# A change to a kernel

A Trainium2 kernel in raw Bass. Each change is traced through the code before it is run; then its result is given, and at the end why.

## The inputs

From the reference program:

~~~python
D_MODEL = 1024
BATCH = 1
SEQ = 256
DEPTH = 1
D_MIX = D_MODEL
D_CONV = D_MIX // 2
CONV_GROUPS = 8
D_GLA = D_MIX - D_CONV
GLA_HEADS = 4
HEAD_V = D_GLA // GLA_HEADS
HEAD_K = HEAD_V // 2
D_GLA_K = GLA_HEADS * HEAD_K
GATE_RANK = 16
GATE_NORMALIZER = 16.0
CHUNK = 64
D_FF = 2816
CONV_WIDTH = 3
EPS = 1e-6
SPLIT_SIZES = (D_CONV, D_CONV, D_CONV,
               D_GLA_K, D_GLA_K, D_GLA, D_GLA,
               GATE_RANK, GATE_RANK)
D_IN = sum(SPLIT_SIZES)
QBLK = 128
P_DIM = 256
MLA_HEADS = 8
Q_LORA = 256
KV_LORA = 128
NOPE_D = 64
ROPE_D = 32
V_D = 64
ROPE_THETA = 10000.0
ML_HEADS = 4
ML_HD = 128
ML_W = ML_HEADS * ML_HD
CONV_K = 4
MIX_W = MLA_HEADS * V_D + ML_W
IN_W = Q_LORA + KV_LORA + ROPE_D + ML_W + ML_W + ML_HEADS + ML_HEADS
N_GROUPS = 4
EXPERTS_PER_GROUP = 8
N_EXPERTS = N_GROUPS * EXPERTS_PER_GROUP
TOP_K = 2
D_EXPERT = 256
MOE_BLK = 128
_drawn_inputs = setup_inputs
def setup_inputs(seed=0):
    out = dict(first_inputs(seed))
    for name, value in second_inputs(seed + 1).items():
        if name != "x":
            out[name + "_2"] = value
    return out
def setup_inputs(seed=0):
    import zlib
    import numpy as np
    out = dict(_drawn_inputs(seed))
    spreads = {}
    factors = {'gate_bias_fwd': 2.871,
     'gate_bias_bwd': 2.804,
     'q_norm_g_2': 8.0,
     'kv_norm_g_2': 7.984,
     'conv_b_2': 3.882,
     'b_igate_2': 64.0,
     'mh_norm_g_2': 13.791,
     'ml_skip_2': 24.863,
     'b_router_group_2': 64.0,
     'b_router_expert_2': 42.057,
     'norm_ple_g_2': 64.0,
     'norm_ffn_g_2': 6.189}
    for name, (base, spread) in spreads.items():
        noise = np.random.default_rng([zlib.crc32(name.encode()), seed]).standard_normal(out[name].shape)
        drawn = base * np.exp(spread * noise) if base else spread * noise
        out[name] = jnp.asarray(drawn.astype(out[name].dtype))
    for name, factor in factors.items():
        out[name] = (out[name] * factor).astype(out[name].dtype)
    return out
~~~

## The kernel

This version passes the check below. Parts that the changes do not touch are left out, as marked.

~~~python
from contextlib import ExitStack
import numpy as np
import concourse.bass as bass
from concourse import mybir
F32 = mybir.dt.float32
F32R = mybir.dt.float32r
BF16 = mybir.dt.bfloat16
I32 = mybir.dt.int32
ALU = mybir.AluOpType
ACT = mybir.ActivationFunctionType
AX = mybir.AxisListType.X
P = 128
SEQ = 256
TB = SEQ // P
D = 1024
KD = D // P
# ... lines 17 to 47 left out
ROWS = (("norm_mix_pre", 8), ("norm_ffn_pre", 8), ("conv_a", 12), ("gate_bias_fwd", 2), ("gate_bias_bwd", 2),
        ("gla_head_norm", 1), ("norm_mix_g_2", 8), ("q_norm_g_2", 2), ("kv_norm_g_2", 1), ("conv_w_2", 16),
        ("conv_b_2", 4), ("mh_norm_g_2", 4), ("ml_skip_2", 4), ("norm_ffn_g_2", 8), ("norm_ple_g_2", 8))
def build(nc, a, out):
    with ExitStack() as ctx:
        sems = {}
        STEPS = {
            "pe_mix1": (("lr_done", 1), ("q_done", 1), ("pre_done", 2), ("k_done", 1), ("v_done", 2), ("gc_done", 2),
                        ("scores_done", 4), ("kot_done", 2), ("gv_done", 2), ("kv_done", 3), ("gb_done", 2),
                        ("o_done", 2), ("go_done", 2), ("onT_done", 2)),
# ... lines 58 to 79 stand in the diff
            base = 0
            for step, count in steps:
                shared[step] = (group, base)
                base += count
        def at(name, n):
            return n + shared[name][1] if name in shared else n
        def sig(name):
            name = shared[name][0] if name in shared else name
            if name not in sems:
                sems[name] = ctx.enter_context(nc.semaphore(name))
            return sems[name]
        def sb(name, shape, dt=F32):
            return ctx.enter_context(nc.sbuf_tensor(name, shape, dt))
        ps = ctx.enter_context(nc.psum_tensor("ps", [P, 8, 512], F32))
        x_tok = sb("x_tok", [P, TB, D])
# ... lines 95 to 97 left out
        hT = hh[:, TB * D:2 * TB * D].rearrange("p (k t) -> p k t", k=KD)
# ... lines 99 to 103 left out
        ident = sb("ident", [P, P])
        ones = sb("ones", [P, P])
# ... lines 106 to 110 left out
        stat = sb("stat", [P, 64])
# ... lines 112 to 115 left out
        arena = sb("arena", [P, NAR])
# ... lines 117 to 126 left out
        off = [0]
        def take(n):
            o = off[0]
            off[0] += n
            assert off[0] <= NAR, off
            return arena[:, o:o + n]
        def v3(t, a_):
            return t.rearrange("p (a b) -> p a b", a=a_)
# ... lines 135 to 151 left out
        off[0] += -off[0] % 8
        Q_IN = off[0]
# ... lines 154 to 161 left out
        wlr = v3(take(48 * KD), KD)
# ... lines 163 to 168 left out
        h1 = [v3(rounded("h1_high", junk_at, 0, 2 * D), KD), v3(rounded("h1_low", hh_at, 0, 2 * D), KD)]
        y1 = [v3(rounded("y1_high", arena_at, Q_IN, 2 * D), KD), v3(rounded("y1_low", hh_at, 2 * D, 2 * D), KD)]
        off[0] = 0
        iot = take(SEQ)
        ustrict = take(P)
        wr = v3(take(288), KD)
        brt = take(36)
# ... lines 176 to 179 left out
        off[0] += -off[0] % 8
        cwp = [take(12) for _ in range(2)]
        bns = v3(take(48), 8)
# ... lines 183 to 190 stand in the diff
        FRONT = NAR - 4 * UNIT
        assert off[0] <= FRONT
        off[0] = FRONT
        uact = [v3(take(512), 2) for _ in range(2)]
        gact = [v3(take(512), 2) for _ in range(2)]
        cgt = [v3(take(512), 2) for _ in range(2)]
        cvt = [v3(take(512), 2) for _ in range(2)]
        KEEP = off[0]
        assert (arena_at // 4 + KEEP) % 8 == 0
        w_up_hl = [v4(t, 4, KD) for t in split_pair("w_up", arena_at, KEEP, 4096)]
        uact_hl = [v4(t, 2, 2) for t in split_pair("uact", arena_at, KEEP + 8192, 1024)]
        hT_hl = [v3(t, KD) for t in split_pair("hT", W_at, 0, 2048)]
# ... lines 203 to 205 left out
        off[0] = KEEP
        csq = take(256)
        nmax, nmaxh, rsum = (v3(take(16), TB) for _ in range(3))
        off[0] += 208
# ... lines 210 to 220 left out
        assert off[0] <= KEEP + UNIT
        off[0] = KEEP + UNIT
# ... lines 223 to 226 left out
        assert off[0] <= KEEP + 2 * UNIT
        off[0] = KEEP + 2 * UNIT
# ... lines 229 to 232 left out
        assert off[0] <= NAR
        off[0] = FRONT
# ... lines 235 to 237 left out
        assert off[0] <= KEEP
# ... lines 239 to 249 left out
        ucol = stat[:, 52:60]
# ... lines 251 to 254 left out
        off[0] = ROUTE
        RK = v3(take(64), 2)
        WK = v3(take(64), 2)
        rint = take(16).bitcast(I32)
# ... lines 259 to 265 stand in the diff
        rgt = take(56)
        pT = v3(take(512), 2)
        assert off[0] <= PTOK
# ... lines 269 to 272 left out
        assert 768 <= ROUTE and TEMP + 512 <= off[0] - 512
        sg = arena[:, PTOK:PTOK + 256]
        aT = v3(arena[:, PTOK + 256:PTOK + 512], 2)
        SC = mask2[:].rearrange("p a t -> p (a t)")
        xg = v3(junk[:], KD)
        Yp = v3(gbc[:], 2)
# ... lines 279 to 336 left out
        def _(sp):
            for b in range(TB):
                sp.dma_start(x_tok[:, b, :], a["x"][0, b * P:(b + 1) * P, :]).then_inc(sig("x_landed"), 16)
# ... lines 340 to 368 left out
            sp.wait_ge(sig("x_ready"), 2)
            for dst, src in ((wr[:, :, 0:N_GRP], a["w_router_group_2"][0].rearrange("(k p) n -> p k n", p=P)),
                             (wr[:, :, N_GRP:36], a["w_router_expert_2"][0].rearrange("(k p) n -> p k n", p=P)),
                             (brt[:, 0:N_GRP], a["b_router_group_2"][0:1, :].broadcast_to([P, N_GRP])),
                             (brt[:, N_GRP:36], a["b_router_expert_2"][0:1, :].broadcast_to([P, N_EXP])),
# ... lines 374 to 376 left out
                             (ptok, a["p_2"][0, 0].rearrange("(b p) c -> p b c", p=P))):
# ... lines 378 to 393 left out
            def load_chunk(n):
                g, j = divmod(chunk_of(n), CPG)
                sp.dma_start(ring(n), w_moe[g, j]).then_inc(sig(f"ring{n % RING}_landed"), 16)
# ... lines 397 to 403 stand in the diff
            for n in range(RING, NITEM):
                g, j = divmod(n - RING, CPG)
                if j == 0:
# ... lines 407 to 427 left out
        def _(pool):
            pool.memset(ident[:], 0.0).then_inc(sig("cleared"), 1)
            pool.memset(ones[:], 1.0).then_inc(sig("cleared"), 1)
# ... lines 431 to 437 left out
            pool.affine_select(out=ident[:], in_=ident[:], compare_op=ALU.not_equal, fill=1.0, base=0,
# ... lines 439 to 449 left out
            pool.wait_ge(sig("x_ready"), 2)
            n = 0
            for t, v in ((sel4, 0.0), (cmask, 0.0), (ustrict, 1.0), (onesr[0:4], 1.0), (quarter[:, 0, :], 0.0), (quarter[:, 1, :], 0.25)):
# ... lines 453 to 463 left out
            pool.affine_select(out=sel4[0:4], in_=sel4[0:4], compare_op=ALU.not_equal, fill=-1.0, base=0,
                               pattern=[[-1, 4], [0, P]], channel_multiplier=1).then_inc(sig("const2"), 1)
            pool.wait_ge(sig("const2"), 1)
            pool.affine_select(out=cmask[:, 0:P], in_=cmask[:, 0:P], compare_op=ALU.is_ge, fill=NEG, base=0,
                               pattern=[[1, P]], channel_multiplier=-1).then_inc(sig("const2"), 1)
            pool.wait_ge(sig("const2"), 2)
# ... lines 470 to 475 stand in the diff
            pool.memset(vext[:, :, :, 128:129], 1.0).then_inc(sig("edges_ready"), 1)
            pool.memset(v2[:, :, :, VD:VD + 1], 1.0).then_inc(sig("edges_ready"), 1)
            pool.wait_ge(sig("edges_ready"), 3)
# ... lines 479 to 489 left out
                pool.wait_ge(sig("sel_built"), 6 + n)
            pool.tensor_copy(selr, selw).then_inc(sig("sel_built"), 1)
            pool.wait_ge(sig("sel_built"), 8)
# ... lines 493 to 498 stand in the diff
                count[0] += 1
                ins.then_inc(sig("act_chain"), 1)
                act.wait_ge(sig("act_chain"), count[0])
            act.dma_start(prow[0:NROW, :], a["rows"]).then_inc(sig("rows_landed"), 16)
            act.dma_start(frow3, a["conv_ffn"][0].rearrange("t (r c) -> r t c", c=P)).then_inc(sig("frow_landed"), 16)
            def norm(r, halves=range(TB)):
                for b in halves:
                    if r == 0:
                        act.wait_ge(sig("x_landed"), 32)
                    else:
                        act.wait_ge(sig("x_ready"), 2 * (r - 1) + b + 1)
                    link(act.activation(junk[:], x_tok[:, b, :], ACT.Square, scale=D ** -0.5,
                                        accum_out=stat[:, 4 * r + b:4 * r + b + 1]))
                    if r == 0 and b == 0:
                        act.wait_ge(sig("cleared"), 8)
                    act.activation(stat[:, 4 * r + 2 + b:4 * r + 3 + b], stat[:, 4 * r + b:4 * r + b + 1], ACT.Sqrt,
                                   bias=epsc[:]).then_inc(sig("std_ready"), 1)
            def hand_over(r, b):
                n = 2 * r + b
                for h in range(2):
# ... lines 519 to 522 left out
                    act.activation(junk[:, 512 * h:512 * h + 512], ps[:, 4 + 2 * b + h, :], ACT.Square, scale=D ** -0.5,
                                   accum_out=stat[:, 60 + h:61 + h]).then_inc(sig("ysq_ready"), 1)
                act.wait_ge(sig("yms_ready"), n + 1)
                act.activation(stat[:, 42 + 4 * r + b:43 + 4 * r + b], stat[:, 40 + 4 * r + b:41 + 4 * r + b], ACT.Sqrt)\
# ... lines 527 to 530 left out
                for h in range(2):
                    act.wait_ge(sig("xh_ready"), 2 * n + h + 1)
                    act.activation(junk[:, 512 * h:512 * h + 512], x_tok[:, b, 512 * h:512 * h + 512], ACT.Square, scale=D ** -0.5,
                                   accum_out=stat[:, 62 + h:63 + h]).then_inc(sig("xhsq_ready"), 1)
                act.wait_ge(sig("xms_ready"), n + 1)
                act.activation(stat[:, c + 2:c + 3], stat[:, c:c + 1], ACT.Sqrt).then_inc(sig("std_ready"), 1)
                act.wait_ge(sig("rstd_ready"), n + 1)
                act.mul(hn[:, b, 512:D], x_tok[:, b, 512:D], stat[:, c + 2:c + 3]).then_inc(sig("hn_half"), 1)
            def round_h(j):
                b, h = divmod(j, 2)
                act.wait_ge(sig("hT_ready"), 4 + j + 1)
                o = (slice(None), slice(4 * h, 4 * h + 4), slice(b * P, b * P + P))
                act.copy(hT_hl[0][o], hT[o]).then_inc(sig("hT_high"), 1)
# ... lines 544 to 546 left out
            for j in range(4):
                b, h = divmod(j, 2)
                act.wait_ge(sig("hT_ready"), j + 1)
                o = (slice(None), slice(4 * h, 4 * h + 4), slice(b * P, b * P + P))
                act.copy(h1[0][o], hT[o]).then_inc(sig("h1_high"), 1)
            def round_panel(n, chunks=range(4)):
# ... lines 553 to 555 left out
                for c in chunks:
                    act.copy(piece(panel_hl(n)[0], n, c), piece(panel(n), n, c)).then_inc(sig("dense_high"), 1)
            round_panel(0)
            act.wait_ge(sig("lr_done"), at("lr_done", 1))
            act.copy(lr[0:48], ps[0:48, 2, 0:SEQ]).then_inc(sig("lr_ready"), 1)
# ... lines 561 to 568 left out
            act.copy(kT, ps[:, 6, :]).then_inc(sig("k_ready"), 1)
            round_panel(2)
            for b in range(TB):
                act.wait_ge(sig("v_done"), at("v_done", b + 1))
                act.copy(v_tok[:, b, :], ps[:, (7, 2)[b], :]).then_inc(sig("v_ready"), 1)
# ... lines 574 to 580 left out
            for h in range(2):
                act.wait_ge(sig("gc_done"), at("gc_done", h + 1))
                act.copy(gcT[:, 2 * h:2 * h + 2, :], ps[:, 3 + h, :]).then_inc(sig("gc_ready"), 1)
            round_panel(4)
            for b in range(TB):
                act.wait_ge(sig("kot_done"), at("kot_done", b + 1))
                act.copy(kot[:, b], ps[:, b, :]).then_inc(sig("kot_ready"), 1)
            round_panel(5)
            for h in range(2):
                act.wait_ge(sig("gb_done"), at("gb_done", h + 1))
                act.copy(gbT[:, 2 * h:2 * h + 2, :], ps[:, 2 + h, :]).then_inc(sig("gb_ready"), 1)
# ... lines 592 to 595 left out
            act.copy(y1[0][:, 0:4, :], yT[:, 0:4, :]).then_inc(sig("y1_high"), 1)
            act.wait_ge(sig("oms_ready"), at("oms_ready", 1))
            act.activation(stat[:, 28:36], stat[:, 20:28], ACT.Sqrt, scale=1.0 / P, bias=epsc[:]).then_inc(sig("ostd_ready"), 1)
# ... lines 599 to 605 left out
            for b in range(TB):
                act.wait_ge(sig("yb_ready"), at("yb_ready", b + 1))
                o = (slice(None), slice(4, 8), slice(b * P, b * P + P))
                act.copy(y1[0][o], yT[o]).then_inc(sig("y1_high"), 1)
# ... lines 610 to 615 left out
            def split_up(p, q, h):
                act.wait_ge(sig(f"up_landed{q}"), h * 32 + 32)
                for c in range(4):
# ... lines 619 to 621 left out
                    act.copy(w_up_hl[0][:, c], U[q][:, :, g, i * P:(i + 1) * P]).then_inc(sig("up_high"), 1)
            def conv_mlp(p, q, h, more=True):
# ... lines 624 to 635 left out
                for i in range(2):
                    if not (isinstance(p, int) and p == 0):
                        act.wait_ge(sig("down_used"), p * 2 + i)
                    act.copy(w_dn_hl[0][:, i], DN[q][:, i]).then_inc(sig("down_high"), 1)
# ... lines 640 to 642 left out
                act.copy(uact_hl[0][:, q], uact[q]).then_inc(sig("uact_high"), 1)
            act.wait_ge(sig("x_ready"), 2)
# ... lines 645 to 654 left out
            for i in range(2):
                act.wait_ge(sig("up_used"), p * 4 + 2 * i + 1)
                act.copy(last_dn[0][i], DN[0][:, i]).then_inc(sig("down_high"), 1)
# ... lines 658 to 664 left out
                act.copy(uact_hl[0][:, 0, i], uact[0][:, i]).then_inc(sig("uact_high"), 1)
# ... lines 666 to 676 left out
            act.activation(stat[:, 48:52], stat[:, 48:52], ACT.Sqrt, bias=epsc[:]).then_inc(sig("cstd_ready"), 1)
# ... lines 678 to 680 left out
            for h in range(2):
                act.wait_ge(sig("xm_done"), at("xm_done", h + 1))
                act.copy(xmT[:, 2 * h:2 * h + 2, 3:259], v3(ps[:, 6 + h, :], 2)).then_inc(sig("xm_ready"), 1)
# ... lines 684 to 692 left out
            for hp in range(4):
                act.wait_ge(sig("ka_done"), at("ka_done", hp + 1))
                act.copy(kTa[0:64, 2 * hp:2 * hp + 2, :], v3(ps[0:64, 4 + hp, :], 2)).then_inc(sig("kn_ready"), 1)
            for b in range(TB):
                act.wait_ge(sig("v2_done"), at("v2_done", b + 1))
                act.copy(v2[:, b, :, 0:VD], v3(ps[:, b, :], A_HEADS)).then_inc(sig("v2_ready"), 1)
            for h in range(2):
                act.wait_ge(sig("mq_done"), at("mq_done", h + 1))
                act.copy(mqT[:, 2 * h:2 * h + 2, :], v3(ps[:, 2 + h, :], 2)).then_inc(sig("mq_ready"), 1)
# ... lines 702 to 709 left out
            for b in range(TB):
                act.wait_ge(sig("mv_done"), at("mv_done", b + 1))
                act.copy(vext[:, b, :, 0:128], v3(ps[:, 4 + b, :], 4)).then_inc(sig("mv_ready"), 1)
            act.wait_ge(sig("nt_done"), at("nt_done", 1))
            act.wait_ge(sig("sel_built"), 5)
            for r in (0, 64):
                act.copy(nm[r:r + A_HEADS], ps[r:r + A_HEADS, 7, 0:256]).then_inc(sig("nm_high"), 1)
            for h in range(M_HEADS):
                act.activation(xcT[:, h, :], xcT[:, h, :], ACT.Copy, scale=par_c("ml_skip_2", h)).then_inc(sig("skip_ready"), 1)
            for n, (kb, h, heads) in enumerate(ST):
                act.wait_ge(sig("st_done"), n + 1)
                act.activation((EA, EB)[kb][:, h:h + heads, :], v3(ps[:, n % 2, :], heads), ACT.Exp).then_inc(sig("e_ready"), 1)
            act.activation(small[:, 8:9], epsc[:], ACT.Sqrt).then_inc(sig("table_ready"), 1)
            for b in range(TB):
                act.wait_ge(sig("oT_done"), at("oT_done", b + 1))
# ... lines 725 to 730 stand in the diff
            act.wait_ge(sig("msub_ready"), at("msub_ready", 1))
            act.activation(sm[4], sm[4], ACT.Exp).then_inc(sig("rt_exp"), 1)
            act.wait_ge(sig("rounds_ready"), 1)
            for name in ("sc_ready", "sg_ready", "ypa_ready", "ypb_ready", "aT_ready"):
                act.sem_inc(sig(name), 1)
            def act_step(n):
# ... lines 737 to 739 left out
                act.copy(SC, ps[:, 0, 0:256]).then_inc(sig("sc_ready"), 1)
                act.wait_ge(sig("at_done"), n + 2)
                act.copy(aT, v3(ps[:, 3, 0:256], 2)).then_inc(sig("aT_ready"), 1)
                act.wait_ge(sig("downw_used"), n * DNC + 2 * DNC)
                act.copy(Yp[:, 1, :], ps[:, 2, :]).then_inc(sig("ypb_ready"), 1)
                act.copy(Yp[:, 0, :], ps[:, 3, :]).then_inc(sig("ypa_ready"), 1)
# ... lines 746 to 755 left out
            for b in range(TB):
                act.wait_ge(sig("rple_ready"), b + 1)
                for half in range(2):
                    act.wait_ge(sig("pg_done"), 2 * b + half + 1)
                    act.activation(sgate[:, b, 512 * half:512 * half + 512], ps[:, 4 + 2 * b + half, :],
                                   ACT.Sigmoid, scale=stat[:, 18 + b:19 + b]).then_inc(sig("sgate_ready"), 1)
# ... lines 762 to 771 left out
        def _(dve):
            def link(ins, count=[0]):
                count[0] += 1
                ins.then_inc(sig("dve_chain"), 1)
                dve.wait_ge(sig("dve_chain"), count[0])
# ... lines 777 to 782 left out
            def norm(r, gain):
# ... lines 784 to 789 left out
                for j in range(4):
                    b, h = divmod(j, 2)
                    dve.wait_ge(sig("hT_done"), 4 * r + j + 1)
                    dve.tensor_tensor(hT[:, 4 * h:4 * h + 4, b * P:(b + 1) * P],
                                      ps[:, h, :].rearrange("p (k t) -> p k t", k=4),
                                      par_c(gain, 4 * h, 4).unsqueeze(2).broadcast_to([P, 4, P]),
                                      ALU.mult).then_inc(sig("hT_ready"), 1)
            def turn_out(r, gain, j):
# ... lines 798 to 800 left out
                dve.tensor_tensor(hT[:, 4 * h:4 * h + 4, b * P:(b + 1) * P], v3(ps[:, bank, :], 4),
                                  par_c(gain, 4 * h, 4).unsqueeze(2).broadcast_to([P, 4, P]), ALU.mult).then_inc(sig("hT_ready"), 1)
            def hand_over(r, gain):
                dve.wait_ge(sig("gbc_landed"), 16 * (r + 1))
                for b in range(TB):
# ... lines 806 to 822 left out
                    for h in range(2):
                        o = (slice(None), b, slice(512 * h, 512 * h + 512))
                        dve.scalar_tensor_tensor(x_tok[o], hn[o], ry, x_tok[o], ALU.mult, ALU.add).then_inc(sig("xh_ready"), 1)
                    dve.wait_ge(sig("xh_ready"), 2 * n + 2)
                    dve.sem_inc(sig("x_ready"), 1)
# ... lines 828 to 834 left out
                    dve.reciprocal(stat[:, c + 2:c + 3], stat[:, c + 2:c + 3]).then_inc(sig("rstd_ready"), 1)
# ... lines 836 to 840 left out
            def lower_h(j):
# ... lines 842 to 844 left out
                dve.tensor_tensor(hT_hl[1][o], hT[o], hT_hl[0][o].bitcast(F32), ALU.subtract).then_inc(sig("hT_low"), 1)
            norm(0, "norm_mix_pre")
            for j in range(4):
# ... lines 848 to 850 left out
                dve.tensor_tensor(h1[1][o], hT[o], h1[0][o].bitcast(F32), ALU.subtract).then_inc(sig("h1_low"), 1)
# ... lines 852 to 877 left out
            dve.sem_inc(sig("rest_ready"), 1)
# ... lines 879 to 903 left out
            for k in range(3):
# ... lines 905 to 916 left out
                dve.sem_inc(sig("S_ready"), 1)
# ... lines 918 to 935 left out
            dve.tensor_reduce(stat[:, 20:28], v3(osq.rearrange("p a t -> p (a t)"), 8), AX, ALU.add).then_inc(sig("oms_ready"), 1)
# ... lines 937 to 995 left out
            dve.sem_inc(sig("tap_done"), 1)
            dve.sem_inc(sig("uact_ready"), 1)
# ... lines 998 to 1029 left out
            dve.wait_ge(sig("const2"), 3)
# ... lines 1031 to 1045 left out
            dve.sem_inc(sig("ang_ready"), 1)
# ... lines 1047 to 1116 left out
            dve.sem_inc(sig("warg_all"), 1)
# ... lines 1118 to 1175 left out
            dve.sem_inc(sig("mvar_ready"), 1)
            dve.wait_ge(sig("mstd_ready"), 1)
            link(dve.reciprocal(mstd, mstd))
            for b in range(TB):
                for h in range(M_HEADS):
                    v = hmt[:, b, h * P:(h + 1) * P]
                    dve.tensor_scalar(v, v, mmv[:, 2 * h + b, 0:1], mstd[:, 2 * h + b:2 * h + b + 1],
                                      ALU.subtract, ALU.mult).then_inc(sig("hmn_ready"), 1)
            dve.wait_ge(sig("skip_ready"), at("skip_ready", 4))
            for b in range(TB):
                dve.wait_ge(sig("hmT_done"), at("hmT_done", b + 1))
                y = hT[:, 4:8, b * P:(b + 1) * P]
                link(dve.tensor_tensor(y, v3(ps[:, 2 + b, :], 4),
# ... lines 1189 to 1217 stand in the diff
            def wide(t, n):
                return t.unsqueeze(2).broadcast_to([P, 2, n])
            def first_max(vals, top, hot, io, n):
                link(dve.tensor_reduce(top, vals, AX, ALU.max))
                link(dve.tensor_tensor(hot, vals, wide(top, n), ALU.is_equal))
# ... lines 1223 to 1230 stand in the diff
            em = e32[0]
            link(dve.tensor_tensor(em.rearrange("p b (g e) -> p b g e", g=N_GRP),
                                   el_.rearrange("p b (g e) -> p b g e", g=N_GRP),
                                   g4[2].unsqueeze(3).broadcast_to([P, 2, N_GRP, EPG]), ALU.add))
# ... lines 1235 to 1254 stand in the diff
                                   marks.unsqueeze(1).broadcast_to([P, NGRP8, MAXR - 1]), ALU.is_gt))
            link(dve.tensor_reduce(rtab[:, 0:8], v3(rgt, 8), AX, ALU.add))
# ... lines 1257 to 1264 stand in the diff
            def dve_step(n, g, r):
                e0 = COLS * g
                rank = RK[:, :, e0:e0 + COLS].unsqueeze(3).broadcast_to([P, 2, COLS, CAP])
                wt = WK[:, :, e0:e0 + COLS].unsqueeze(3).broadcast_to([P, 2, COLS, CAP])
                slots = iot[:, bass.ds(r * CAP, CAP)].unsqueeze(1).unsqueeze(1).broadcast_to([P, 2, COLS, CAP])
                hot4, oh4, ohw4 = (t.rearrange("p b (c s) -> p b c s", c=COLS) for t in (hot, OH, OHW))
                scale = stat[:, 14:16].unsqueeze(2).broadcast_to([P, 2, COLS * CAP])
# ... lines 1272 to 1279 left out
                for h, name in ((0, "a"), (1, "b")):
                    dve.wait_ge(sig(f"gx{name}_done"), n + 2)
                    dve.tensor_tensor(xg[:, 4 * h:4 * h + 4, :], v3(ps[:, h, :], 4),
                                      par_c("norm_ffn_g_2", 4 * h, 4).unsqueeze(2).broadcast_to([P, 4, P]),
# ... lines 1284 to 1287 left out
            for g in range(NGRP8):
                if g == NGRP8 - 1:
                    for q in range(4):
                        b, half = divmod(q, 2)
# ... lines 1292 to 1298 left out
            for b in range(TB):
                dve.wait_ge(sig("moe_done"), b + 1)
                dve.tensor_tensor(x_tok[:, b, :], x_tok[:, b, :],
                                  ps[:, 4 + 2 * b:6 + 2 * b, :].rearrange("p a b -> p (a b)"), ALU.add).then_inc(sig("x_ready"), 1)
            turned(4, "norm_ple_g_2")
            for b in range(TB):
                dve.wait_ge(sig("std_ready"), 2 * 4 + b + 1)
                dve.reciprocal(stat[:, 18 + b:19 + b], stat[:, 18 + b:19 + b]).then_inc(sig("rple_ready"), 1)
            dve.wait_ge(sig("pw_ready"), 4)
            for b in range(TB):
                for half in range(2):
# ... lines 1310 to 1312 left out
                    dve.tensor_tensor(x_tok[o], x_tok[o], sgate[o], ALU.add).then_inc(sig("xo_ready"), 1)
# ... lines 1314 to 1323 left out
        def _(pe):
# ... lines 1325 to 1331 left out
            def norm(r):
                for j in range(4):
                    b, h = divmod(j, 2)
                    pe.wait_ge(sig("hn_ready"), 2 * r + b + 1)
                    if j >= 2:
                        pe.wait_ge(sig("hT_ready"), 4 * r + j - 1)
# ... lines 1338 to 1340 left out
                pe.wait_ge(sig("hT_ready"), 4 * r + 4)
# ... lines 1342 to 1472 left out
            pe.wait_ge(sig("x_ready"), 2)
# ... lines 1474 to 1496 left out
            pe.sem_inc(sig("down_used"), 1)
# ... lines 1498 to 1512 left out
            pe.sem_inc(sig("mlp_done"), 2)
            pe.wait_ge(sig("a2_landed"), 16)
            for b in range(TB):
                turn_h(2, b)
                pe.wait_ge(sig("hT_ready"), 4 * 2 + 2 * b + 2)
# ... lines 1518 to 1522 left out
            pe.sem_inc(sig("a2_used"), 1)
# ... lines 1524 to 1533 left out
            pe.sem_inc(sig("xm_used"), 1)
# ... lines 1535 to 1551 left out
            pe.sem_inc(sig("zw_used"), 1)
# ... lines 1553 to 1589 left out
            pe.sem_inc(sig("uq_used"), 1)
# ... lines 1591 to 1601 left out
            pe.wait_ge(sig("krope_spread"), 1)
# ... lines 1603 to 1637 left out
            def turned_scores(n):
# ... lines 1639 to 1643 left out
                else:
                    pe.wait_ge(sig("e_ready"), at("e_ready", n - 1))
# ... lines 1646 to 1653 left out
            def attend(n):
                b, hq, bank = PV[n]
                pe.wait_ge(sig("e_ready"), at("e_ready", 3 * hq + 2 + b))
# ... lines 1657 to 1691 left out
            for b in range(TB):
                pe.wait_ge(sig("o_ready"), 3 + b)
                for k in range(4):
                    last = pe.transpose(ps[:, b, k * P:(k + 1) * P], otok[:, b, k * P:(k + 1) * P], ident[:])
                last.then_inc(sig("oT_done"), 1)
            def turn_hm():
                pe.wait_ge(sig("hmn_ready"), at("hmn_ready", 8))
                for b in range(TB):
                    for h in range(M_HEADS):
                        last = pe.transpose(ps[:, 2 + b, h * P:(h + 1) * P], hmt[:, b, h * P:(h + 1) * P], ident[:])
                    last.then_inc(sig("hmT_done"), 1)
            def out_product(b, half, ks):
                for k in ks:
                    last = pe.matmul(ps[:, 4 + 2 * b + half, :], hT[:, k, b * P:(b + 1) * P], PAN[4 + half][:, k, :],
                                     start=(k == 0), stop=(k == KD - 1))
                return last
            pe.wait_ge(sig("pm_ready"), 4)
            for b in range(TB):
                pe.wait_ge(sig("at_ready"), at("at_ready", b + 1))
                for half in range(2):
                    pe.wait_ge(sig(f"wo{half}_landed"), 16)
# ... lines 1713 to 1750 stand in the diff
            pe.wait_ge(sig("rounds_ready"), 1)
            pe.wait_ge(sig("step_clear"), 2)
            for name, n in (("gxa_done", 1), ("gxb_done", 1), ("oht_done", 1), ("at_done", 1), ("upw_used", UPC), ("downw_used", DNC)):
                pe.sem_inc(sig(name), n)
            def landed_chunk(n):
                pe.wait_ge(sig(f"ring{n % RING}_landed"), 16 * (n // RING + 1))
            def gather(n):
                pe.wait_ge(sig("oh_ready"), n + 2)
                pe.wait_ge(sig("sc_ready"), n + 1)
                for h, name in ((0, "a"), (1, "b")):
                    pe.wait_ge(sig(f"xg{name}_ready"), n + 1)
                    for k in range(4 * h, 4 * h + 4):
                        for b in range(TB):
                            last = pe.matmul(ps[:, h, (k % 4) * P:(k % 4 + 1) * P], x_tok[:, b, k * P:(k + 1) * P], OH[:, b, :],
                                             start=(b == 0), stop=(b == 1))
                    last.then_inc(sig(f"gx{name}_done"), 1)
            def expert_up(n, g):
                pe.wait_ge(sig("ypb_ready"), n + 1)
                for j in range(UPC):
# ... lines 1770 to 1772 left out
                    for kk in range(2):
                        k = 2 * j + kk
                        for c in range(COLS):
                            last = pe.matmul(ps[CAP * c:CAP * c + CAP, 2, :], xg[:, k, CAP * c:CAP * c + CAP],
                                             up_chunk(CPG * g + j)[:, c, kk, :], start=(k == 0), stop=(k == KD - 1))
# ... lines 1778 to 1813 left out
            def ple_product(done):
                pe.wait_ge(sig("pT_ready"), at("pT_ready", 1))
# ... lines 1816 to 1818 left out
                for q in range(4):
                    b, half = divmod(q, 2)
                    if q >= 2:
                        pe.wait_ge(sig("pw_ready"), q - 1)
                    for k in range(2):
                        last = pe.matmul(ps[:, q % 2, :], pT[:, k, b * P:(b + 1) * P], wple[:, k, 512 * half:512 * half + 512],
# ... lines 1825 to 1828 left out
            for g in range(NGRP8):
                if g == NGRP8 - 1:
                    ple_product(begun)
                rounds = pe.value_load(rint[0:1, g:g + 1], min_val=1, max_val=MAXR)
                with pe.Fori(0, rounds) as r:
# ... lines 1834 to 1840 stand in the diff
                    landed_chunk(NCHUNK + 1 + half)
                    for k in range(KD):
                        last = pe.matmul(ps[:, 4 + 2 * b + half, :], hT[:, k, b * P:(b + 1) * P], wpg[half][:, k, :],
                                         start=(k == 0), stop=(k == KD - 1))
# ... lines 1845 to 1850 left out
def kernel(**inputs):
# ... lines 1852 to 1858 left out
    laid_out["rows"] = _np.concatenate([_np.asarray(inputs[name]).reshape(-1, P) for name, _ in ROWS])
# ... lines 1860 to 1863 left out
    lr = _np.asarray(inputs["w_in"])[0][:, C_LR:C_LR + 32].reshape(KD, P, 32).transpose(1, 0, 2)
    laid_out["w_lr"] = _np.concatenate([lr[:, :, 0:16], lr[:, :, 0:16], lr[:, :, 16:32]], axis=2)
    w2 = _np.asarray(inputs["w_in_2"])[0]
    laid_out["w_a2"] = _np.concatenate([w2[:, 0:C2_XM], w2[:, C2_I:C2_I + 8]], axis=1).reshape(KD, P, C2_XM + 8).transpose(1, 0, 2)
# ... lines 1868 to 1879 left out
~~~

## The check

Each version is built for the chip and then run in the instruction-level simulator with its race detector on. The run must end, and the outputs must be finite and agree with the reference within bounds. A version can fail by a data race, a semaphore race, a deadlock, NaN or inf, wrong values, a read of memory that it has not written, or a refusal by the build. The simulator fills memory that was never written with NaN and refuses most reads of bytes that still belong to an earlier tile. The race detector takes semaphore waits and drains, with what follows from them, as order. Queue order serves between TensorE's matmuls and transposes, except in the row-tile case below; on another engine it does not order a compute instruction's write after an earlier compute instruction's read, whatever the distance. It also counts as data races, when nothing orders them, two engines on one PSUM bank and 32-partition quadrant, reads included; two matmuls from different row tiles of one tiling mode into one bank and quadrant; and two Pool instructions in which different Q7 cores both read or both write the same 16 partitions, the cores being counted from each operand's start partition. A wait on an engine's compute instruction covers its earlier compute instructions. Most reads of SBUF or PSUM bytes last written under another tensor's name are refused, padding included.

## Change 1, to the kernel above

~~~diff
--- before.py
+++ after.py
@@ -58,22 +58,21 @@
             "pe_mix2": (("c_done", 2), ("xm_done", 2), ("cT_done", 2), ("turned_done", 1), ("z2_done", 2),
                         ("gT_done", 1), ("negM_done", 2), ("qa_done", 4), ("ka_done", 4), ("v2_done", 2),
                         ("mq_done", 2), ("sa_done", 6), ("mk_done", 2), ("mv_done", 2), ("nt_done", 1)),
-            "pe_route": (("oT_done", 2), ("hmT_done", 2), ("y2_done", 2), ("logits_done", 1), ("pT_done", 1), ("rank_done", 1)),
+            "pe_route": (("oT_done", 2), ("hmT_done", 2), ("pT_done", 1), ("y2_done", 2), ("logits_done", 2), ("rank_done", 1)),
             "act_mix1": (("lr_ready", 1), ("q_ready", 1), ("ln_ready", 1), ("k_ready", 1), ("v_ready", 2),
                          ("exp_ready", 4), ("gc_ready", 2), ("kot_ready", 2), ("gb_ready", 2),
                          ("osq_ready", 1), ("ostd_ready", 1), ("sgo_ready", 2)),
             "act_mix2": (("cs_ready", 1), ("cstd_ready", 1), ("gln_ready", 1), ("xm_ready", 2), ("sz_ready", 2),
                          ("xc_ready", 4), ("qn_ready", 4), ("kn_ready", 4), ("v2_ready", 2), ("mq_ready", 2),
                          ("floor_ready", 1), ("wexp_ready", 4), ("mk_ready", 2), ("mv_ready", 2), ("nm_high", 2),
-                         ("skip_ready", 4), ("e_ready", 6), ("at_ready", 2)),
+                         ("skip_ready", 4), ("e_ready", 6), ("at_ready", 2), ("pT_ready", 1)),
             "dve_mix1": (("z_ready", 2), ("rest_half", 1), ("cum_ready", 1), ("qk_ready", 6), ("PT_ready", 4),
                          ("m_ready", 2), ("conv_a", 9), ("ya_ready", 1), ("oms_ready", 1), ("on_ready", 2),
                          ("yb_ready", 2)),
             "dve_mix2": (("gz_ready", 2), ("cn_ready", 4), ("gk_ready", 4), ("cT_ready", 2), ("kr_ready", 1), ("csq_ready", 1),
                          ("gi_ready", 1), ("gates_ready", 1), ("conv2_done", 4), ("ucol_ready", 1), ("qr_ready", 4),
                          ("max_ready", 12), ("nmax_ready", 1), ("nm_ready", 1)),
-            "dve_route": (("hmn_ready", 8), ("ym_ready", 2), ("rt_clear", 2), ("pT_ready", 1), ("gsub_ready", 1),
-                          ("msub_ready", 1), ("sel_ready", 1)),
+            "dve_route": (("hmn_ready", 8), ("ym_ready", 2), ("gsub_ready", 1), ("sel_ready", 1), ("msub_ready", 1)),
         }
         shared = {}
         for group, steps in STEPS.items():
@@ -183,8 +182,9 @@
         ROUTE = off[0]
         sel4 = v3(take(512), 4)
         cmask = take(256)
-        off[0] += 256
         onesr = take(256)
+        off[0] += 144
+        counts = take(P).bitcast(BF16)
         ptok = v3(take(512), 2)
         PTOK = off[0] - 512
         frow3 = hn[0:44, 0, 0:3 * P].rearrange("r (t c) -> r t c", t=3)
@@ -259,7 +259,10 @@
         TEMP = off[0]
         rtab = take(16)
         Lg = v3(take(72), 2)
-        e32 = [v3(take(64), 2) for _ in range(6)]
+        e32 = [v3(take(64), 2) for _ in range(3)]
+        chosen = v3(take(32).bitcast(BF16), 2)
+        ranks = e32[0]
+        off[0] += 176
         g4 = [v3(take(8), 2) for _ in range(4)]
         sm = [take(2) for _ in range(12)]
         rcnt = take(8)
@@ -397,7 +400,7 @@
             for n, (name, count) in enumerate((("xm_used", 1), ("zw_used", 1), ("uq_used", 1), ("st_done", 6),
                                                ("pv_done", 4), ("at_ready", at("at_ready", 2)), ("num_done", 4),
                                                ("ym_ready", at("ym_ready", 2)), ("wo_used", 1), ("wo_used", 1),
-                                               ("logits_done", at("logits_done", 1)))):
+                                               ("logits_done", at("logits_done", 2)))):
                 sp.wait_ge(sig(name), count)
                 load_chunk(n)
             sp.wait_ge(sig("rounds_ready"), 1)
@@ -470,6 +473,10 @@
             pool.affine_select(out=ustrict, in_=ustrict, compare_op=ALU.is_gt, fill=0.0, base=0,
                                pattern=[[1, P]], channel_multiplier=-1).then_inc(sig("const2"), 1)
             pool.wait_ge(sig("const2"), 3)
+            pool.tensor_copy(counts[:, 0:P], ustrict).then_inc(sig("const2"), 1)
+            pool.wait_ge(sig("const2"), 4)
+            pool.memset(counts[:, P:2 * P], 1.0).then_inc(sig("const2"), 1)
+            pool.wait_ge(sig("const2"), 5)
             pool.wait_ge(sig("mlp_done"), 1)
             pool.memset(xmT[:, :, 0:3], 0.0).then_inc(sig("edges_ready"), 1)
             pool.wait_ge(sig("edges_ready"), 1)
@@ -493,6 +500,11 @@
             pool.wait_ge(sig("kr_ready"), at("kr_ready", 1))
             pool.tensor_copy(kTa[64:128, 1:A_HEADS, :], kTa[64:128, 0:1, :].broadcast_to([2 * ROPE, A_HEADS - 1, SEQ]))\
                 .then_inc(sig("krope_spread"), 1)
+            pool.wait_ge(sig("y2_done"), at("y2_done", 2))
+            pool.wait_ge(sig("krope_spread"), 1)
+            pool.memset(Yp, 0.0).then_inc(sig("step_clear"), 1)
+            pool.wait_ge(sig("step_clear"), 1)
+            pool.memset(SC, 0.0).then_inc(sig("step_clear"), 1)
         @block.scalar
         def _(act):
             def link(ins, count=[0]):
@@ -725,6 +737,8 @@
                 act.copy(hT[:, 0:4, b * P:(b + 1) * P], v3(ps[:, b, :], 4)).then_inc(sig("at_ready"), 1)
             act.wait_ge(sig("mvar_ready"), 1)
             act.activation(mstd, mstd, ACT.Sqrt, bias=epsc[:]).then_inc(sig("mstd_ready"), 1)
+            act.wait_ge(sig("pT_done"), at("pT_done", 1))
+            act.copy(pT, v3(ps[:, 0, :], 2)).then_inc(sig("pT_ready"), 1)
             norm(3)
             act.wait_ge(sig("gsub_ready"), at("gsub_ready", 1))
             act.activation(g4[1], g4[1], ACT.Exp).then_inc(sig("rt_exp"), 1)
@@ -1189,29 +1203,24 @@
                                        par_c("mh_norm_g_2", 0, 4).unsqueeze(2).broadcast_to([P, 4, P]), ALU.mult))
                 link(dve.tensor_tensor(y, y, xcT[:, :, b * P:(b + 1) * P], ALU.add))
                 dve.tensor_tensor(y, y, szT[:, :, b * P:(b + 1) * P], ALU.mult).then_inc(sig("ym_ready"), 1)
-            for b in range(TB):
-                dve.wait_ge(sig("y2_done"), at("y2_done", b + 1))
-                dve.tensor_tensor(x_tok[:, b, :], x_tok[:, b, :],
-                                  ps[:, 4 + 2 * b:6 + 2 * b, :].rearrange("p a b -> p (a b)"), ALU.add).then_inc(sig("x_ready"), 1)
-            def turned(r, gain):
-                for j in range(4):
+            def turned(r, gain, js=range(4)):
+                for j in js:
                     b, h = divmod(j, 2)
                     dve.wait_ge(sig("hT_done"), 4 * r + j + 1)
                     dve.tensor_tensor(hT[:, 4 * h:4 * h + 4, b * P:(b + 1) * P],
                                       ps[:, j, :].rearrange("p (k t) -> p k t", k=4),
                                       par_c(gain, 4 * h, 4).unsqueeze(2).broadcast_to([P, 4, P]),
                                       ALU.mult).then_inc(sig("hT_ready"), 1)
-            turned(3, "norm_ffn_g_2")
+            for b in range(TB):
+                dve.wait_ge(sig("y2_done"), at("y2_done", b + 1))
+                dve.tensor_tensor(x_tok[:, b, :], x_tok[:, b, :],
+                                  ps[:, 4 + 2 * b:6 + 2 * b, :].rearrange("p a b -> p (a b)"), ALU.add).then_inc(sig("x_ready"), 1)
+                turned(3, "norm_ffn_g_2", (2 * b, 2 * b + 1))
             for b in range(TB):
                 dve.wait_ge(sig("std_ready"), 2 * 3 + b + 1)
                 link(dve.reciprocal(stat[:, 14 + b:15 + b], stat[:, 14 + b:15 + b]))
-            dve.memset(RK, -1.0).then_inc(sig("rt_clear"), 1)
-            dve.memset(WK, 0.0).then_inc(sig("rt_clear"), 1)
-            dve.wait_ge(sig("rt_clear"), at("rt_clear", 2))
-            dve.wait_ge(sig("logits_done"), at("logits_done", 1))
-            for b in range(TB):
-                link(dve.scalar_tensor_tensor(Lg[:, b, :], ps[:, 0, 36 * b:36 * b + 36], stat[:, 14 + b:15 + b], brt,
-                                              ALU.mult, ALU.add))
+                dve.wait_ge(sig("logits_done"), at("logits_done", b + 1))
+                link(dve.scalar_tensor_tensor(Lg[:, b, :], ps[:, b, 0:36], stat[:, 14 + b:15 + b], brt, ALU.mult, ALU.add))
             gl_, el_ = Lg[:, :, 0:N_GRP], Lg[:, :, N_GRP:36]
             io4 = iot[:, 0:N_GRP].unsqueeze(1).broadcast_to([P, 2, N_GRP])
             io32 = iot[:, 0:N_EXP].unsqueeze(1).broadcast_to([P, 2, N_EXP])
@@ -1223,8 +1232,6 @@
                 link(dve.scalar_tensor_tensor(hot, hot, -64.0, io, ALU.mult, ALU.add))
                 link(dve.tensor_reduce(sm[11], hot, AX, ALU.min))
                 link(dve.tensor_tensor(hot, hot, wide(sm[11], n), ALU.is_equal))
-            dve.wait_ge(sig("pT_done"), at("pT_done", 1))
-            dve.tensor_copy(pT, v3(ps[:, 1, :], 2)).then_inc(sig("pT_ready"), 1)
             first_max(gl_, sm[0], g4[0], io4, N_GRP)
             dve.tensor_tensor(g4[1], gl_, wide(sm[0], N_GRP), ALU.subtract).then_inc(sig("gsub_ready"), 1)
             link(dve.tensor_scalar(g4[2], g4[0], -NEG, NEG, ALU.mult, ALU.add))
@@ -1235,20 +1242,18 @@
             first_max(em, sm[1], e32[1], io32, N_EXP)
             link(dve.scalar_tensor_tensor(em, e32[1], 3 * NEG, em, ALU.mult, ALU.add))
             first_max(em, sm[2], e32[2], io32, N_EXP)
+            dve.tensor_tensor(chosen, e32[1], e32[2], ALU.add).then_inc(sig("sel_ready"), 1)
             dve.tensor_tensor(sm[4], sm[2], sm[1], ALU.subtract).then_inc(sig("msub_ready"), 1)
             dve.wait_ge(sig("rt_exp"), 2)
             link(dve.tensor_reduce(sm[5], g4[1], AX, ALU.add))
             link(dve.scalar_tensor_tensor(sm[5], sm[4], 1.0, sm[5], ALU.add, ALU.mult))
             link(dve.reciprocal(sm[6], sm[5]))
             link(dve.tensor_tensor(sm[7], sm[6], sm[4], ALU.mult))
-            dve.tensor_tensor(e32[3], e32[1], e32[2], ALU.add).then_inc(sig("sel_ready"), 1)
             link(dve.tensor_tensor(e32[1], e32[1], wide(sm[6], N_EXP), ALU.mult))
             link(dve.tensor_tensor(e32[2], e32[2], wide(sm[7], N_EXP), ALU.mult))
             link(dve.tensor_tensor(WK, e32[1], e32[2], ALU.add))
             dve.wait_ge(sig("rank_done"), at("rank_done", 1))
             dve.wait_ge(sig("sel_ready"), at("sel_ready", 1))
-            link(dve.scalar_tensor_tensor(e32[4], v3(ps[:, 3, 0:64], 2), 1.0, e32[3], ALU.add, ALU.mult))
-            link(dve.tensor_scalar(RK, e32[4], -1.0, None, ALU.add))
             link(dve.tensor_reduce(rcnt, ps[:, 3, 64:96].rearrange("p (g c) -> p g c", c=COLS), AX, ALU.max))
             marks = iot.rearrange("p (m t) -> p m t", t=CAP)[:, 1:MAXR, 0]
             link(dve.tensor_tensor(v3(rgt, 8), rcnt.unsqueeze(2).broadcast_to([P, NGRP8, MAXR - 1]),
@@ -1257,8 +1262,8 @@
             link(dve.tensor_scalar(rtab[:, 0:8], rtab[:, 0:8], 1.0, None, ALU.add))
             link(dve.tensor_tensor_scan(rtab[:, 8:16], ones[:, 0:8], rtab[:, 0:8], 0.0, ALU.mult, ALU.add))
             dve.tensor_copy(rint, rtab).then_inc(sig("rounds_ready"), 1)
-            dve.memset(Yp, 0.0).then_inc(sig("step_clear"), 1)
-            dve.memset(SC, 0.0).then_inc(sig("step_clear"), 1)
+            link(dve.scalar_tensor_tensor(ranks, v3(ps[:, 3, 0:64], 2), 1.0, chosen, ALU.add, ALU.mult))
+            link(dve.tensor_scalar(RK, ranks, -1.0, None, ALU.add))
             dve.wait_ge(sig("rounds_ready"), 1)
             for name in ("hot_ready", "oh_ready", "ohw_ready", "xga_ready", "xgb_ready", "a_ready"):
                 dve.sem_inc(sig(name), 1)
@@ -1713,38 +1718,46 @@
                     out_product(b, half, range(4))
                 if b == 0:
                     turn_hm()
-            for b in range(TB):
-                pe.wait_ge(sig("ym_ready"), at("ym_ready", b + 1))
-                for half in range(2):
-                    last = out_product(b, half, range(4, KD))
-                last.then_inc(sig("y2_done"), 1)
-            pe.wait_ge(sig("y2_done"), at("y2_done", 2))
-            pe.sem_inc(sig("wo_used"), 1)
-            def turn_x(r):
-                for j in range(4):
-                    b, h = divmod(j, 2)
+            for k in range(2):
+                for b in range(TB):
+                    last = pe.transpose(ps[:, 0, 256 * k + P * b:256 * k + P * b + P], ptok[:, b, k * P:(k + 1) * P], ident[:])
+            last.then_inc(sig("pT_done"), 1)
+            def turn_x(r, b):
+                for h in range(2):
+                    j = 2 * b + h
                     pe.wait_ge(sig("x_ready"), 2 * (r - 1) + b + 1)
                     for k in range(4):
                         last = pe.transpose(ps[:, j, k * P:(k + 1) * P], x_tok[:, b, (4 * h + k) * P:(4 * h + k + 1) * P], ident[:])
                     last.then_inc(sig("hT_done"), 1)
-            turn_x(3)
-            for b in range(TB):
-                pe.wait_ge(sig("hT_ready"), 4 * 3 + 2 * b + 2)
+            def logits(b):
                 for k in range(KD):
-                    last = pe.matmul(ps[:, 0, 36 * b:36 * b + 36], hT[:, k, b * P:(b + 1) * P], wr[:, k, :],
-                                     start=(k == 0), stop=(k == KD - 1))
-            last.then_inc(sig("logits_done"), 1)
-            for k in range(2):
-                for b in range(TB):
-                    last = pe.transpose(ps[:, 1, 256 * k + P * b:256 * k + P * b + P], ptok[:, b, k * P:(k + 1) * P], ident[:])
-            last.then_inc(sig("pT_done"), 1)
+                    if k % 4 == 0:
+                        pe.wait_ge(sig("hT_ready"), 4 * 3 + 2 * b + k // 4 + 1)
+                    if k == 0 and b == 0:
+                        pe.wait_ge(sig("hT_ready"), 4 * 3 + 2)
+                    last = pe.matmul(ps[:, b, 0:36], hT[:, k, b * P:(b + 1) * P], wr[:, k, :], start=(k == 0), stop=(k == KD - 1))
+                last.then_inc(sig("logits_done"), 1)
+            pe.wait_ge(sig("ym_ready"), at("ym_ready", 1))
+            for half in range(2):
+                last = out_product(0, half, range(4, KD))
+            last.then_inc(sig("y2_done"), 1)
+            pe.wait_ge(sig("ym_ready"), at("ym_ready", 2))
+            out_product(1, 0, range(4, KD))
+            pe.wait_ge(sig("pT_ready"), at("pT_ready", 1))
+            turn_x(3, 0)
+            out_product(1, 1, range(4, KD)).then_inc(sig("y2_done"), 1)
+            pe.wait_ge(sig("y2_done"), at("y2_done", 2))
+            pe.sem_inc(sig("wo_used"), 1)
+            logits(0)
+            turn_x(3, 1)
+            logits(1)
+            tri, every = counts[:, 0:P], counts[:, P:2 * P]
             pe.wait_ge(sig("sel_ready"), at("sel_ready", 1))
-            pe.wait_ge(sig("hT_ready"), 4 * 3 + 4)
-            pe.matmul(ps[:, 3, 0:32], ustrict, e32[3][:, 0, :], start=True, stop=True)
-            pe.matmul(ps[:, 3, 32:64], ones[:], e32[3][:, 0, :], start=True, stop=False)
-            pe.matmul(ps[:, 3, 32:64], ustrict, e32[3][:, 1, :], start=False, stop=True)
-            pe.matmul(ps[:, 3, 64:96], ones[:], e32[3][:, 0, :], start=True, stop=False)
-            pe.matmul(ps[:, 3, 64:96], ones[:], e32[3][:, 1, :], start=False, stop=True).then_inc(sig("rank_done"), 1)
+            pe.matmul(ps[:, 3, 0:32], tri, chosen[:, 0, :], start=True, stop=True)
+            pe.matmul(ps[:, 3, 32:64], every, chosen[:, 0, :], start=True, stop=False)
+            pe.matmul(ps[:, 3, 32:64], tri, chosen[:, 1, :], start=False, stop=True)
+            pe.matmul(ps[:, 3, 64:96], every, chosen[:, 0, :], start=True, stop=False)
+            pe.matmul(ps[:, 3, 64:96], every, chosen[:, 1, :], start=False, stop=True).then_inc(sig("rank_done"), 1)
             pe.wait_ge(sig("x_ready"), 6)
             for n in range(4):
                 pe.matmul(ps[:, 4 + n, :], zb[:, 0:P], zb[:], start=True, stop=False, skip_group_check=True)
@@ -1834,7 +1847,8 @@
                     pe_step(begun + r, g)
                 begun = pe.value_load(rint[0:1, 8 + g:9 + g], min_val=1, max_val=NGRP8 * MAXR)
             scatter(begun, "moe_done")
-            turn_x(4)
+            for b in range(TB):
+                turn_x(4, b)
             for b in range(TB):
                 pe.wait_ge(sig("hT_ready"), 4 * 4 + 2 * b + 2)
                 for half in range(2):
~~~

### Trace

1. The diff, hunk by hunk.
 - STEPS: `pe_route` puts `pT_done` before `y2_done` and gives `logits_done` 2; `pT_ready` moves to `act_mix2`; `rt_clear` goes; `sel_ready` precedes `msub_ready`.
 - Arena at ROUTE: the 256-word gap goes, `onesr` moves, and 144 words plus `counts` (128 words, BF16) come before `ptok`.
 - TEMP area: three `e32`, `chosen` (32 words, BF16), `ranks`, and a 176-word skip.
 - SP: the last `load_chunk` waits for `logits_done` 2.
 - Pool: fills `counts`; later clears `Yp` and `SC` with `step_clear`.
 - ACT: copies `pT` from bank 0.
 - DVE: `turned` runs per b, logits come from banks 0 and 1, clears go, `chosen` is written, RK comes after `rounds_ready`.
 - PE: `pT` transposes move up, `turn_x` is per b, logits per b, ranks from `counts` and `chosen`; `turn_x(4, b)` loops.

2. Shared counts against issue order. PE signals oT 2, hmT 2, pT 1, y2 2, logits 2, rank 1. In the loop b = 0 calls `turn_hm` after both oT signals, so oT and hmT stay in order. ACT signals e 6, at 2, pT 1. DVE signals hmn 8, ym 2, gsub, sel, msub, in that order in the code. Every base agrees with its place.

3. Does the new PE order lock up? PE needs `pT_ready` before `turn_x(3, 0)`. ACT reaches that copy after `mstd`, which needs only DVE's `mvar_ready`, and after `pT_done`, issued earlier on PE. `turn_x(3, 0)` waits for `x_ready` 5; DVE gives it after y2 1, signalled before `out_product(1, 0)`. y2 2 follows, then DVE does its second b. But DVE runs `turned` for (0, 1) before y2 2, needing `hT_done` 13 and 14 from `turn_x(3, 0)`, already issued. `logits(0)` waits for hT 13 + k // 4 and, before its first matmul, for 14 too, `logits(1)` for 15 and 16. No cycle appears.

4. PSUM banks. Bank 0 holds oT until ACT's `at_ready`, which PE has waited for in full; then pT, read by ACT and closed by `pT_ready`; then `turn_x` j = 0; then logits(0), after hT 14, so DVE has left banks 0 and 1. Bank 1 follows likewise. Banks 2 and 3 held hmT; `ym_ready` 2 closes DVE's reads before `turn_x(3, 1)`. The rank matmuls write bank 3 after hT 16. Splitting the logits over two banks keeps PE's logits(1) off the bank from which DVE reads logits(0). These orders hold.

5. The Pool clears. `Yp` lies on `gbc` and `SC` on `mask2`. Pool waits for y2 2, which PE issues after `ym_ready` 2, so the printed DVE work with both is done. The two clears touch different buffers and have a wait between them. PE waits for `step_clear` 2. The Trainium skill says consecutive Pool instructions are no barrier between cores; the waits on `const2` 4 and 5 hold Pool until its writes of `counts` are complete.

6. Removed clears of RK and WK. Both buffers are 64 words, and the remaining `tensor_tensor(WK, ...)` and `tensor_scalar(RK, ...)` write all 64. `ranks` is `em`, dead after the third `first_max`; the chain of `link` waits orders it. `chosen` is 64 BF16 values in 32 words, shape [P, 2, 32], and 0, 1 values are exact in BF16. `sel_ready` covers PE's read.

7. The space map, in words from ROUTE. sel4 0–512, cmask 512–768, onesr 768–1024, skip to 1168, counts 1168–1296, ptok 1296–1808, so PTOK = 1296. Second map, also from ROUTE: RK 0–64, WK 64–128, rint 128–144, TEMP = 144, rtab to 160, Lg to 232, three e32 to 424, chosen to 456, skip 176 to 632, g4 to 664, sm to 688, rcnt to 696, rgt to 752, pT 752–1264. The assert `off[0] <= PTOK` has 1264 <= 1296 and passes. The other assert, if `off[0]` is still 1264 after the unprinted lines, has 656 <= 752 and passes.

8. Does `pT` meet `counts`? pT runs to 1264 and counts starts at 1168: 96 words are shared, BF16 elements 0 to 191 of counts, all of `tri` and the first 64 columns of `every`. Both names are views of `arena`, so a tensor-name check gives no refusal. In the old map pT at 736–1248 lay over onesr at 1024–1280, which the rank matmuls did not read; counts, by contrast, is read later.

9. Who writes last? Pool fills `counts` up to `const2` 5, then goes on to `sel_built`. ACT waits for `sel_built` 5 long before `act.copy(pT, ...)`, so the pT write is last and ordered. PE waits for `pT_ready` before `turn_x(3, 0)`, then reads `tri` and `every` after `sel_ready`. No printed line refills counts. On every schedule the rank matmuls thus read transposed `p_2` data as weights, with no race.

10. What do those bytes give? The overlap is k = 1, tokens 160 to 255 of pT, as fp32. Read as BF16 each word gives a high half (the value rounded down) and a low half made of mantissa bits. If `p_2` has full fp32 mantissas, about one low half in 256 has an all-ones exponent: 128 × 96 = 12288 words, about 48 NaN or inf weights. In `ps[:, 3, ...]` a NaN weight makes its whole output partition NaN, as NaN × 0 is NaN. `rcnt`, `ranks` and RK read those. The drawing of `p_2` is not printed; with few mantissa bits the result would be finite and wrong.

11. The other new reads. `ptok` is transposed earlier than before, and its landing wait is among unprinted lines, so it stays undecided. `tri` and `every` are 128 BF16 columns each, legal operands with `chosen`.

12. Weighing. The overlap of pT and counts is certain and is met at the first rank matmul. It is ordered, so it should show as bad numbers: non-finite values most probably, or merely wrong routing if `p_2` has few mantissa bits. The forecast is NaN or inf on the way, with wrong values as the near alternative.

Verdict before the run: it produces NaN or inf (chance of passing: 4 in 100).

### Result

The version produced NaN or inf.

~~~text
NonfiniteError: arena has 35 nan elements, 0.213623046875%
~~~

## Trying a fix

Step 8 found the fault: `pT` at 752–1264 meets `counts` at 1168–1296. The 35 NaN elements in `arena` agree with step 10's non-finite weights reaching the rank results. One repair is to end `pT` by 1168; cutting `off[0] += 176` by the 96 shared words does so.

~~~diff
--- before.py
+++ after.py
@@ -263,5 +263,5 @@
         chosen = v3(take(32).bitcast(BF16), 2)
         ranks = e32[0]
-        off[0] += 176
+        off[0] += 80
         g4 = [v3(take(8), 2) for _ in range(4)]
         sm = [take(2) for _ in range(12)]
~~~

With 80 words skipped, `g4` starts at 536, `rgt` ends at 656 and `pT` takes 656–1168, just below `counts`. The asserts read 1168 <= 1296 and 656 <= 656 if the unprinted lines leave `off[0]` alone. The small routing buffers now likely lie wholly under the round buffers from `TEMP`; the `link` waits have ended their use by then. The earlier tenants `cmask` and `onesr` were already overlaid. A pass is likely; a hidden use of those words is the main risk. Chance of passing: 90 in 100.

The patched version passed the check.

The pass confirms the cure: `pT` now ends where `counts` begins, with no order added and nothing of the change given up. It was not run on a chip. The message counts NaN in `arena`, not in `ps`, so "reaching the rank results" reads too much into it. "the `link` waits have ended their use" is also incomplete: `rt_exp` covers ACT's writes of `g4[1]` and `sm[4]`. That the round buffers span 512 words from `TEMP` was a guess at left-out lines.

## Why change 1 failed

The rule comes from the code: two live views of `arena` may not share words, and `off[0] <= PTOK` bounds `pT` only by the start of `ptok`, which says nothing of `counts`. Before the change the rank matmuls were safe because they read `ustrict`, placed below ROUTE, and `ones`, a tensor of its own. A chip would multiply by the same overwritten bytes and rank wrongly; not run.

The trace in hindsight. The forecast was right. Step 8 decided it with the 96-word overlap, and step 9 showed that the `pT` write comes last; both hold when recounted. Step 10's 48 non-finite weights are for the whole overlap. The message's 35 at 0.213623046875% means 16384 elements, the size of one 128 × 128 BF16 operand, likely `tri`: its 8192 words would give about 32.

The result settles step 10's doubt about `p_2`: its mantissas do yield NaN in BF16 halves. Step 12's alternative of finite wrong values falls away. Step 11's doubt about the landing of `ptok` is closed by the check, since the patched version differs from the failing one only in the skip. Step 9's order through `sel_built` rests partly on left-out Pool lines, and step 7's second assert on the left-out lines before it.

To carry over. When a change puts a new long-lived view into a hand-laid arena that is carved twice from one base, add up both layouts in words and compare the new view with every later-written view; an assert against a farther mark such as `PTOK` does not protect it.
